# A change to a kernel

A Trainium2 kernel in raw Bass. Each change is traced through the code before it is run; then its result is given, and at the end why.

## The inputs

From the reference program:

~~~python
D_MODEL = 1024
BATCH = 1
SEQ = 512
DEPTH = 2
CHUNK = 64
Q_BLOCK = 128
D_MIX = D_MODEL
MLA_HEADS = 8
QK_NOPE = 64
QK_ROPE = 32
V_DIM = 64
Q_LORA = 256
KV_LORA = 128
ROPE_THETA = 10000.0
SGU_GROUPS = 4
SGU_GROUP_DIM = 64
SGU_WIDTH = SGU_GROUPS * SGU_GROUP_DIM
SGU_BLOCK = 128
LRU_HEADS = 4
LRU_HEAD_DIM = 64
LRU_WIDTH = LRU_HEADS * LRU_HEAD_DIM
CONV_W = 4
LRU_C = 8.0
D_IN = Q_LORA + KV_LORA + QK_ROPE + 2 * SGU_WIDTH + 2 * LRU_WIDTH
IN_SPLITS = (Q_LORA,
             Q_LORA + KV_LORA,
             Q_LORA + KV_LORA + QK_ROPE,
             Q_LORA + KV_LORA + QK_ROPE + SGU_WIDTH,
             Q_LORA + KV_LORA + QK_ROPE + 2 * SGU_WIDTH,
             Q_LORA + KV_LORA + QK_ROPE + 2 * SGU_WIDTH + LRU_WIDTH)
D_FF = 2816
N_EXPERTS = 8
TOP_K = 2
D_FF_EXPERT = 1408
N_DENSE = (DEPTH + 1) // 2
N_MOE = DEPTH // 2
NEG_INF = -1e30
kernel_name = "hybrid_mla_sgu_rglru_moe_trunk"
~~~

The reference program's inputs, by name, type and shape:

~~~text
x: float32 [1, 512, 1024]
c: float32 [1, 1024]
w_mod: float32 [2, 1024, 6144]
b_mod: float32 [2, 6144]
pre_mix_g: float32 [2, 1024]
post_mix_g: float32 [2, 1024]
w_in: float32 [2, 1024, 1440]
q_norm_g: float32 [2, 256]
w_uq: float32 [2, 256, 768]
kv_norm_g: float32 [2, 128]
w_ukv: float32 [2, 128, 1024]
sgu_ln_g: float32 [2, 256]
sgu_ln_b: float32 [2, 256]
sgu_w: float32 [2, 4, 128, 128]
sgu_b: float32 [2, 4, 128]
conv_w: float32 [2, 4, 256]
conv_b: float32 [2, 256]
lru_wa: float32 [2, 4, 64, 64]
lru_ba: float32 [2, 256]
lru_wx: float32 [2, 4, 64, 64]
lru_bx: float32 [2, 256]
lru_lambda: float32 [2, 256]
w_o: float32 [2, 1024, 1024]
pre_ffn_g: float32 [2, 1024]
post_ffn_g: float32 [2, 1024]
ffn_w_gate: float32 [1, 1024, 2816]
ffn_w_up: float32 [1, 1024, 2816]
ffn_w_down: float32 [1, 2816, 1024]
moe_router: float32 [1, 1024, 8]
moe_w_gate: float32 [1, 8, 1024, 1408]
moe_w_up: float32 [1, 8, 1024, 1408]
moe_w_down: float32 [1, 8, 1408, 1024]
~~~

## The kernel

This version passes the check below. Parts that the changes do not touch are left out, as marked.

~~~python
from contextlib import ExitStack
import numpy as np
import concourse.bass as bass
from concourse import mybir
F32 = mybir.dt.float32
F32R = mybir.dt.float32r
I32 = mybir.dt.int32
U32 = mybir.dt.uint32
ALU = mybir.AluOpType
ACT = mybir.ActivationFunctionType
AX = mybir.AxisListType
P = 128
L = 2
S = 512
T = S // P
D = 1024
KD = D // P
HEADS, NOPE, ROPE, VD = 8, 64, 32, 64
# ... lines 19 to 24 left out
FF, FFE, E = 2816, 1408, 8
NB = FFE // P
UNIT = 2048
RAWS, SPLS, MRAWS = 4, 3, 6
# ... lines 29 to 38 left out
MODC = 6 * D // 512
# ... lines 40 to 45 left out
def plan():
    units = []
    def mod(m):
        for kh in range(2):
            units.append(("mod", m // MODC, m % MODC, kh))
    for m in range(4):
        mod(m)
    for l in range(L):
# ... lines 54 to 61 left out
        if l == 0:
            m = 10
            for g, blocks in enumerate(GROUPS):
# ... lines 65 to 69 left out
                step = 3 if len(blocks) == 6 else 4
# ... lines 71 to 78 left out
UNITS = plan()
WEIGHTS = [r for r, u in enumerate(UNITS) if u[0] != "mod"]
MODS = [r for r, u in enumerate(UNITS) if u[0] == "mod"]
SB = len(WEIGHTS)
W_IN = [WEIGHTS.index(UNITS.index(("win", l, 0, 0))) for l in range(L)]
W_O = [WEIGHTS.index(UNITS.index(("wo", l, 0, 1))) for l in range(L)]
W_FF = WEIGHTS.index(UNITS.index(("gate", 0, 0, 0)))
def build(nc, a, out):
    with ExitStack() as ctx:
        place = [16512]
        def at(name, offset, shape, dt=F32):
            return nc.alloc_sbuf_tensor_at(name, shape, dt, offset=offset)
# ... lines 91 to 94 left out
        X_, RAW_, HT_, SPL_ = region(16384), region(32768), region(32768), region(49152)
        W_ = region(57856)
        x = at("x", X_, [P, T, D])
        raw = at("raw", RAW_, [P, RAWS, UNIT])
        spl = at("spl", SPL_, [P, SPLS, 2, UNIT], F32R)
        hT = at("hT", HT_, [P, 2, KD, S], F32R)
        yT = at("yT", HT_, [P, 2, KD, S], F32R)
        zq = at("zq", W_, [P, T, QKR])
        qT = at("qT", W_, [P, 3, S])
# ... lines 104 to 110 stand in the diff
        pT = at("pT", W_ + 27136, [P, T, S])
        T1 = W_ + 35328
        lt = at("lt", T1, [P, 4, 2, S])
        vb = at("vb", T1, [P, T, S])
        qb = at("qb", T1 + 8192, [P, 2, S])
        kb = at("kb", T1 + 12288, [P, 2, S])
        full = at("full", T1 + 8192, [P, 2, S])
# ... lines 118 to 120 left out
        tmpm = at("tmpm", T1, [P, 2, D])
        act = at("act", W_, [P, 2, 6, S], F32R)
        yf = at("yf", W_ + 24576, [P, T, D])
# ... lines 124 to 131 stand in the diff
        lgt = at("lgt", W_ + 42496, [P, S])
        xg = [at(f"xg{b}", W_ + 18944 * b, [P, D]) for b in range(2)]
        acte = [at(f"acte{b}", W_ + 4096 + 2048 * b, [P, 512]) for b in range(2)]
        sge = [at(f"sge{b}", W_ + 8192 + 2048 * b, [P, 512]) for b in range(2)]
# ... lines 136 to 197 left out
        modc = keep("modc", [P, 4, KD])
# ... lines 199 to 212 left out
        router = keep("router", [P, KD, E])
        iot = keep("iot", [P, MAXT])
        assert place[0] <= 229344, place[0]
        ps = ctx.enter_context(nc.psum_tensor("ps", [P, 8, 512], F32))
        tiles_dram = nc.dram_tensor("scratch", ((SCRATCH_TILES + 3) * P, D), F32).ap()
        scratch = tiles_dram[0:SCRATCH_TILES * P, :]
        def sem(name):
            return ctx.enter_context(nc.semaphore(name))
        raw_full = [sem(f"raw_full{i}") for i in range(RAWS)]
        mraw_full = [sem(f"mraw_full{i}") for i in range(MRAWS)]
        pool_read, pool_chain, xn_scale = sem("pool_read"), sem("pool_chain"), sem("xn_scale")
        mod_read, hi_ready, lo_ready, w_used, mod_ps, mod_out = map(sem, (
            "mod_read", "hi_ready", "lo_ready", "w_used", "mod_ps", "mod_out"))
        x_dma, c_dma, par_dma, lpar_dma, post_dma, zero_dma, out_dma = map(sem, (
            "x_dma", "c_dma", "par_dma", "lpar_dma", "post_dma", "zero_dma", "out_dma"))
# ... lines 228 to 235 stand in the diff
            "sw_ps", "sw_cp", "sw_ready", "bn_done", "sd_ready", "vn_ready", "mix_ps", "ysg_ready", "ysT_ps"))
        yT_hi, yT_ready = sem("yT_hi"), sem("yT_ready")
        xc_ready, gate_ps, gate_t, la_ready, ea_ready, lq_ready, lsq_ready, ylru = map(sem, (
            "xc_ready", "gate_ps", "gate_t", "la_ready", "ea_ready", "lq_ready", "lsq_ready", "ylru"))
        bd_ready, col_ps, col_ready, kr_ready, q_in, v2_ready = map(sem, (
            "bd_ready", "col_ps", "col_ready", "kr_ready", "q_in", "v2_ready"))
        qs_ready, zqn_ready, qkT_ps, att_in, v_ps, v_ready = map(sem, (
            "qs_ready", "zqn_ready", "qkT_ps", "att_in", "v_ps", "v_ready"))
        q_ps, k_ps, q_ev, k_ev, s_ps, nm_ready, exp_ready, pn_ready, pt_ps, pt_ev, o_ps = map(sem, (
            "q_ps", "k_ps", "q_ev", "k_ev", "s_ps", "nm_ready", "exp_ready", "pn_ready", "pt_ps", "pt_ev", "o_ps"))
        wo_ps, ye_free = sem("wo_ps"), sem("ye_free")
        gu_ps, silu_ready, act_mul, act_hi, act_ready, dn_ps, dn_ev = map(sem, (
            "gu_ps", "silu_ready", "act_mul", "act_hi", "act_ready", "dn_ps", "dn_ev"))
        lg_ps, msk_ready, pos_ps, gexp_in, gexp, tab_ready, scat_dma = map(sem, (
            "lg_ps", "msk_ready", "pos_ps", "gexp_in", "gexp", "tab_ready", "scat_dma"))
        lgt_ps, lgt_ready, slots_ready = sem("lgt_ps"), sem("lgt_ready"), sem("slots_ready")
        thr_ready, half_ready = sem("thr_ready"), sem("half_ready")
# ... lines 253 to 262 left out
        def src_of(u):
# ... lines 264 to 274 left out
            n, f, step = l, c, kh
            return a["ffn_w_down"][0, P * f:P * (f + step), 512 * n:512 * n + 512].rearrange(
                "(k p) n -> p k n", p=P), step, 512
        def score(i):
            bank, c0 = SCORE_AT[i]
# ... lines 280 to 285 stand in the diff
            return 4 * EW[j // 4][1] if j < 4 * len(EW) else min(2, NB - 2 * (j - 4 * len(EW))) * D
        def mod_done(m, kh):
# ... lines 288 to 509 left out
        def _(eng):
            mm = nc.tensor.matmul
            def mm3(o, lhs, rhs, start, stop):
                (lh, ll), (rh, rl) = lhs, rhs
                mm(o, lh, rh, start=start, stop=False)
                mm(o, lh, rl, start=False, stop=False)
                return mm(o, ll, rh, start=False, stop=stop)
            def unit_of(s, k, w):
                v = spl[:, s % SPLS, :, 0:k * w].rearrange("p h (k n) -> p h k n", k=k)
                return lambda kk, c0, n: (v[:, 0, kk, c0:c0 + n], v[:, 1, kk, c0:c0 + n])
            def hi_lo(t, k, c0, n):
                return t[:, 0, k, c0:c0 + n], t[:, 1, k, c0:c0 + n]
            def tr(o, i):
                return nc.tensor.transpose(o, i, ident[:])
            def mod(m, bank):
                c = m % MODC
                eng.wait_ge(*mod_done(m, 1))
                if m:
                    eng.wait_ge(mod_out, m)
                v = acc[:, m % 2, :]
                if c // 2 in (2, 5):
                    mm(ps[:, bank, :], ones[:], v, start=True, stop=True, skip_group_check=True)
                    for q in range(4):
                        b = bmod[:, m // MODC, 4 * c + q:4 * c + q + 1].to_broadcast([P, P])
                        last = mm(ps[:, bank, P * q:P * q + P], b, ident[:], start=False, stop=True,
                                  skip_group_check=True)
                else:
# ... lines 537 to 551 stand in the diff
                u = unit_of(s, 4, w)
                eng.wait_ge(lo_ready, s + 1)
                if part == 0 and kh == 0:
                    for t0 in (0, 2):
                        for kk in range(4):
                            eng.wait_ge(hT_ready, KD * 2 * l + max(kk + 1, t0 + 2))
                            for t in (t0, t0 + 1):
                                last = mm3(ps[:, t, :], u(kk, P * t, P), hi_lo(hT, kk, 0, S), kk == 0, False)
                    last.then_inc(w_used, 1)
# ... lines 561 to 563 left out
                for t in range(T):
                    if part == 1 and kh == 0 and t == 2:
                        eng.wait_ge(sw_cp, l + 1)
                    if part == 1 and kh == 0 and t == 3 and l == 0:
                        eng.wait_ge(mod_out, 5)
                    for kk in range(4):
                        k = 4 * kh + kk
                        if part == 0 and kh == 1 and t == 0:
                            eng.wait_ge(hT_ready, KD * 2 * l + k + 1)
# ... lines 573 to 575 left out
                        else:
                            last = mm3(o, u(kk, P * t, P), hi_lo(hT, k, 0, S), k == 0, k == 7)
                    if kh and t < 3:
# ... lines 579 to 588 stand in the diff
                last.then_inc(sw_ps, 1)
                in_proj(l, 1, 0)
# ... lines 591 to 630 left out
            def queries(l, h):
                n = HEADS * l + h
                if n:
# ... lines 634 to 639 stand in the diff
            def keys(l, h):
                n = HEADS * l + h
# ... lines 642 to 645 left out
                mm(ps[0:NOPE, 1, :], wukv[:, h, 0:NOPE], qT[:, 2, :], start=True, stop=True).then_inc(k_ps, 1)
            def scores(l, h):
                n = HEADS * l + h
                eng.wait_ge(q_ev, n + 1)
# ... lines 650 to 666 left out
            def values(l, h):
                n = HEADS * l + h
                eng.wait_ge(pt_ev, T * (n + 1))
# ... lines 670 to 676 left out
            def attention(l):
                for h in range(2):
# ... lines 679 to 684 stand in the diff
                    else:
                        eng.wait_ge(yT_ready, 8 * l + 4)
                        eng.wait_ge(q_ev, HEADS * (l + 1))
                        if l == 0:
                            eng.wait_ge(mod_out, 9)
                        eng.wait_ge(lo_ready, W_O[l] + 1)
                        out_tile(l, 0, 0, 0)
                        eng.wait_ge(exp_ready, T * HEADS * (l + 1))
# ... lines 693 to 702 left out
                    if l == 0 and h in MOD_AFTER:
                        eng.wait_ge(q_ev, min(h + 3, HEADS))
                        mod(MOD_AFTER[h], 0)
            def out_tile(l, n, i, t):
                u = unit_of(W_O[l] + 2 * n + i, 4, 512)
                for kk in range(4):
                    last = mm3(ps[:, 2 * t + n, :], hi_lo(yT, 4 * (1 - i) + kk, P * t, P), u(kk, 0, 512),
                               i == 0 and kk == 0, i == 1 and kk == 3)
                return last
            def out_proj(l):
# ... lines 713 to 735 stand in the diff
                            if f >= 2:
# ... lines 737 to 750 stand in the diff
                                    last.then_inc(w_used, 1)
                                elif k == KD - 1 and i == 1:
                                    last.then_inc(gu_ps, 1)
                            if b == 0 and 2 * c > blocks[0]:
                                if g:
                                    eng.wait_ge(dn_ev, 8 * g)
# ... lines 757 to 759 left out
                    eng.wait_ge(mod_out, m)
                    step = 3 if len(blocks) == 6 else 4
                    if g == 3:
                        break
                    for n in range(2):
                        for f0 in range(blocks[0], blocks[-1] + 1, step):
                            u = unit_of(s, step, 512)
                            eng.wait_ge(lo_ready, s + 1)
                            for t in range(T):
                                if downs and f0 == blocks[0]:
                                    eng.wait_ge(dn_ev, 4 * (downs - 1) + t + 1)
                                for i in range(step):
                                    f = f0 + i
                                    if t == 0 and n == 0:
                                        eng.wait_ge(act_ready, f + 1)
                                    last = mm3(ps[:, 4 + t, :], hi_lo(act, f - blocks[0], P * t, P), u(i, 0, 512),
                                               f == blocks[0], f == blocks[-1])
                                if t < 3 and f0 + step > blocks[-1]:
                                    last.then_inc(dn_ps, 1)
                            last.then_inc(w_used, 1)
                            s += 1
                            if f0 == blocks[0]:
                                if n == 0:
                                    eng.wait_ge(act_mul, blocks[-1])
                                mod(m, 0)
                                m += 1
# ... lines 786 to 811 stand in the diff
                    last = nc.tensor.transpose(ps[:, 1, E * t:E * t + E], lgt[0:E, P * t:P * t + P], ident[0:E, 0:E])
                last.then_inc(lg_ps, 1)
# ... lines 814 to 833 left out
            def item(i, h, next_pair):
# ... lines 835 to 876 left out
                for j in range(4 * len(EW), EU):
                    f0 = 2 * (j - 4 * len(EW))
                    step = min(2, NB - f0)
# ... lines 880 to 922 left out
            eng.wait_ge(xn_ready, T)
            for k in range(KD):
                if k == 7:
                    mod(3, 7)
                    eng.wait_ge(mod_out, 4)
                for t in range(T):
# ... lines 929 to 942 stand in the diff
                    route()
                    experts()
        @block.scalar
        def _(eng):
            A = nc.scalar.activation
            chain = [0]
            def link(ins):
                chain[0] += 1
                ins.then_inc(act_chain, 1)
                eng.wait_ge(act_chain, chain[0])
            def hi(s):
                r = WEIGHTS[s]
                n = size_of(UNITS[r])
                eng.wait_ge(raw_full[r % RAWS], 16 * (r // RAWS + 1))
                if s >= SPLS:
                    eng.wait_ge(w_used, s - SPLS + 1)
                A(spl[:, s % SPLS, 0, 0:n], raw[:, r % RAWS, 0:n], ACT.Copy).then_inc(hi_ready, 1)
            def root(out_, in_, scale, e):
                return A(out_, in_, ACT.Sqrt, scale=scale, bias=eps[:, e:e + 1])
            def post_stat(s, t, y, junk):
                link(A(junk, y, ACT.Square, accum_out=ss[:, t:t + 1]))
                root(rms[:, t:t + 1], ss[:, t:t + 1], 1.0 / D, 0).then_inc(pss, 1)
            def pre_stat(s, t):
                if s:
                    eng.wait_ge(x_upd, T * (s - 1) + t + 1)
                elif t == 0:
# ... lines 969 to 994 stand in the diff
                w0 = W_IN[l]
                for s in range(w0 + 2, w0 + 5):
                    hi(s)
                for j in (2, 3):
                    eng.wait_ge(*((zc_ps, 3 * l + j + 1) if j < 3 else (w_used, w0 + 2)))
# ... lines 1000 to 1002 left out
                for which in range(2):
                    for j in range(2):
                        last = A(lt[:, 1 + which, j, :], ps[:, 2 * which + j, :], ACT.Tanh, scale=0.5,
                                 bias=hb[:, which, l, j:j + 1])
# ... lines 1007 to 1067 left out
                for h in range(HEADS):
                    if h and h % 2 == 0:
                        eng.wait_ge(o_ps, HEADS * l + h)
# ... lines 1071 to 1077 left out
                        keys(h + 2)
                    if h == 0:
                        hi(W_O[l] + 2)
# ... lines 1081 to 1100 stand in the diff
                    eng.wait_ge(*w_end)
                    if f >= 2:
                        eng.wait_ge(act_mul, f - 1)
                    A(sgf[:, f % 2, :], ps[:, 2 * (f % 2), :], ACT.Silu).then_inc(silu_ready, 1)
                    eng.wait_ge(act_mul, f + 1)
                    A(act[:, 0, f % 6, :], actf[:, f % 2, :], ACT.Copy).then_inc(act_hi, 1)
                for g, blocks in enumerate(GROUPS):
# ... lines 1108 to 1114 left out
                        s += 2
                    for i in range(4 if g < 3 else 1):
                        hi(s + 2)
# ... lines 1118 to 1126 stand in the diff
                def part(i, j):
                    eng.wait_ge(mraw_full[j % MRAWS], i * (16 * EU // MRAWS) + 16 * (j // MRAWS + 1))
                    w = unit_size(j % EU)
                    for q in range(2):
                        eng.wait_ge(w_used, i * (2 * EU) + (SB + 2 * (j - SPLS) + (2 if j == 2 else q + 1)))
                        c = slice(w // 2 * q, w // 2 * q + w // 2)
                        A(spl[:, (SB + j) % SPLS, 0, D * q:D * q + w // 2], mraw[:, j % MRAWS, c], ACT.Copy).then_inc(half_ready, 1)
# ... lines 1134 to 1214 left out
            eng.dma_start(cond[:, 0, :], a["c"][0].rearrange("(p k) -> p k", k=KD)).then_inc(c_dma, 16)
# ... lines 1216 to 1221 left out
            A(colp[:], ps[:, 0, 0:2 * P].rearrange("p (a b) -> p a b", a=2)[:, :, 0:96], ACT.Copy).then_inc(col_ready, 1)
            eng.wait_ge(xn_scale, 1)
            for t in range(T):
                A(xn[:, t, :], x[:, t, :], ACT.Copy, scale=rinv[:, t:t + 1]).then_inc(xn_ready, 1)
            eng.wait_ge(col_ready, 1)
            link(A(sp[:, 0], lcol[:, 3], ACT.Abs))
            A(sp[:, 0], sp[:, 0], ACT.Exp, scale=-1.0).then_inc(sp_a, 1)
            eng.wait_ge(sp_b, 1)
# ... lines 1230 to 1240 stand in the diff
        @block.vector
        def _(eng):
            V = nc.vector
            chain = [0]
            def link(ins):
                chain[0] += 1
                ins.then_inc(dve_chain, 1)
                eng.wait_ge(dve_chain, chain[0])
# ... lines 1249 to 1251 left out
            def lo(s):
                r = WEIGHTS[s]
                n = size_of(UNITS[r])
                eng.wait_ge(hi_ready, s + 1)
                V.tensor_tensor(spl[:, s % SPLS, 1, 0:n], raw[:, r % RAWS, 0:n],
                                spl[:, s % SPLS, 0, 0:n].bitcast(F32), ALU.subtract).then_inc(lo_ready, 1)
# ... lines 1258 to 1277 left out
            def mod_evict(m, bank):
                l, c = divmod(m, MODC)
                kind, half = divmod(c, 2)
                eng.wait_ge(mod_ps, m + 1)
                if kind in (2, 5):
                    slot = 0 if kind == 2 else 1 + l
                    eng.wait_ge(post_dma, 64 if l and kind == 2 else 48)
                    g = gp[:, slot, 512 * half:512 * half + 512]
                    V.tensor_tensor(g, ps[:, bank, :], g, ALU.mult).then_inc(mod_out, 1)
                else:
                    k = slice(4 * half, 4 * half + 4)
                    dst = (modn if l else modc)[:, {0: 0, 1: 1, 3: 2, 4: 3}[kind], k]
                    ins = V.tensor_tensor(dst, ps[:, bank, 0:4], bmod[:, l, 4 * c:4 * c + 4], ALU.add)
                    if kind in (1, 4):
                        link(ins)
                        ins = V.scalar_tensor_tensor(out=dst, in0=dst, scalar=1.0, in1=gpre[:, kind // 4, l, k],
                                                     op0=ALU.add, op1=ALU.mult)
                    after(ins, mod_out, m + 1)
            def pre_tile(s, t):
                eng.wait_ge(rms_ready, T * s + t + 1)
                link(V.reciprocal(rinv[:, t:t + 1], rms[:, t:t + 1]))
                V.tensor_scalar(xn_of(s)[:, t, :], x[:, t, :], rinv[:, t:t + 1], None, ALU.mult).then_inc(
                    xn_ready, 1)
            def post_tile(s, t, y, slot, tmp):
                eng.wait_ge(pss, T * s + t + 1)
                link(V.reciprocal(rinv[:, t:t + 1], rms[:, t:t + 1]))
                link(V.scalar_tensor_tensor(out=tmp[:, t % 2, :].rearrange("p (n c) -> p n c", n=2), in0=y,
                                            scalar=rinv[:, t:t + 1],
# ... lines 1306 to 1328 stand in the diff
            def mixer(l):
                w0 = W_IN[l]
# ... lines 1331 to 1334 left out
                for j in range(2):
                    eng.wait_ge(zc_ps, 3 * l + j + 1)
# ... lines 1337 to 1456 left out
                        V.tensor_scalar(p, p, am[:, 0, h % 4, i:i + 1], None, ALU.mult).then_inc(pn_ready, 1)
                queries(0)
# ... lines 1459 to 1464 stand in the diff
                    if l == 0 and h - 1 in MOD_AFTER:
                        mod_evict(MOD_AFTER[h - 1], 0)
                    if h + 1 < HEADS:
# ... lines 1468 to 1476 left out
                    if h == 1:
                        lo(W_O[l] + 2)
                tile_lo(l, 7, 3, ps[:, 2, :])
# ... lines 1480 to 1496 stand in the diff
                    eng.wait_ge(*w_end)
                    eng.wait_ge(silu_ready, f + 1)
# ... lines 1499 to 1501 left out
                    V.tensor_tensor(act[:, 1, f % 6, :], actf[:, f % 2, :], act[:, 0, f % 6, :].bitcast(F32),
                                    ALU.subtract).then_inc(act_ready, 1)
                def down_evict(g, n, w_last):
                    for t in range(T):
                        eng.wait_ge(*((dn_ps, 6 * g + 3 * n + t + 1) if t < 3 else (w_used, w_last)))
                        o = yf[:, t, 512 * n:512 * n + 512]
                        if g:
                            V.tensor_tensor(o, ps[:, 4 + t, :], o, ALU.add).then_inc(dn_ev, 1)
                        else:
                            V.tensor_copy(o, ps[:, 4 + t, :]).then_inc(dn_ev, 1)
                for g, blocks in enumerate(GROUPS):
# ... lines 1513 to 1526 left out
                    for i in range(4):
# ... lines 1528 to 1534 left out
                            down_evict(g, 0, s)
                        if i == 2:
# ... lines 1537 to 1555 stand in the diff
                V.tensor_copy(lgt[0:E, :], ps[0:E, 0, :]).then_inc(lgt_ready, 1)
                eng.wait_ge(lg_ps, 1)
# ... lines 1558 to 1569 left out
                V.tensor_tensor(msk[:, 0:T], oh[:, 0], oh[:, 1], ALU.add).then_inc(msk_ready, 1)
# ... lines 1571 to 1726 left out
            def softplus():
                eng.wait_ge(sp_c, 1)
                link(V.tensor_scalar(sp[:, 1], sp[:, 1], 1.0, None, ALU.subtract))
                link(V.tensor_scalar(sp[:, 3], sp[:, 1], 0.0, None, ALU.is_equal))
                link(V.tensor_tensor(sp[:, 1], sp[:, 1], sp[:, 3], ALU.add))
                link(V.reciprocal(sp[:, 1], sp[:, 1]))
                link(V.tensor_tensor(sp[:, 2], sp[:, 2], sp[:, 1], ALU.mult))
                link(V.tensor_tensor(sp[:, 2], sp[:, 2], sp[:, 3], ALU.add))
                link(V.tensor_tensor(sp[:, 2], sp[:, 2], sp[:, 0], ALU.mult))
                link(V.tensor_scalar(sp[:, 3], lcol[:, 3], -1.0, 0.0, ALU.mult, ALU.max))
                link(V.tensor_tensor(sp[:, 2], sp[:, 2], sp[:, 3], ALU.add))
                link(V.tensor_scalar(nsp[:], sp[:, 2], -4.0, None, ALU.mult))
                link(V.tensor_scalar(hb[:], lcol[:, 1:3], 0.5, None, ALU.mult))
            eng.wait_ge(cond_ready, 1)
            mod_sum(0)
            eng.wait_ge(rms_ready, T)
# ... lines 1743 to 1749 left out
            after(V.tensor_scalar(sp[:, 1], sp[:, 0], 1.0, None, ALU.add), sp_b, 1)
            mod_sum(3)
# ... lines 1752 to 1769 stand in the diff
                    route()
                    experts()
# ... lines 1772 to 1790 left out
~~~

## The check

Each version is built for the chip and then run in the instruction-level simulator with its race detector on. The run must end, and the outputs must be finite and agree with the reference within bounds. A version can fail by a data race, a semaphore race, a deadlock, NaN or inf, wrong values, a read of memory that it has not written, or a refusal by the build. The simulator fills memory that was never written with NaN and refuses most reads of bytes that still belong to an earlier tile. The race detector takes semaphore waits and drains, with what follows from them, as order. Queue order serves between TensorE's matmuls and transposes, except in the row-tile case below; on another engine it does not order a compute instruction's write after an earlier compute instruction's read, whatever the distance. It also counts as data races, when nothing orders them, two engines on one PSUM bank and 32-partition quadrant, reads included; two matmuls from different row tiles of one tiling mode into one bank and quadrant; and two Pool instructions in which different Q7 cores both read or both write the same 16 partitions, the cores being counted from each operand's start partition. A wait on an engine's compute instruction covers its earlier compute instructions. Most reads of SBUF or PSUM bytes last written under another tensor's name are refused, padding included.

## Change 1, to the kernel above

~~~diff
--- before.py
+++ after.py
@@ -104,7 +104,7 @@
         wuq = at("wuq", W_ + 6656, [P, 2, HEADS, P])
         wukv = at("wukv", W_ + 6656 + 8192, [P, HEADS, NOPE + VD])
         xn = at("xn", W_ + 18944, [P, T, D])
-        xnf = at("xnf", HT_, [P, T, D])
+        xnf = at("xnf", W_ + 24576, [P, T, D])
         zuv = at("zuv", W_ + 18944, [P, T, 2 * SGU])
         zxy = at("zxy", W_ + 27136, [P, 4, S])
         pr = at("pr", W_ + 18944, [P, T, S])
@@ -124,8 +124,10 @@
         sgf = at("sgf", W_ + 40960, [P, 2, S])
         actf = at("actf", W_ + 45056, [P, 2, S])
         tmpf = at("tmpf", W_ + 49152, [P, 2, D])
+        junkf = at("junkf", W_ + 20480, [P, D])
+        stage = {s: at(f"stage{s}", o, [P, KD, 2, P]) for s, o in ((1, W_), (2, W_ + 40960))}
         mraw = at("mraw", RAW_, [P, MRAWS, UNIT])
-        hTf = at("hTf", HT_, [P, KD, S])
+        hTf = [at(f"hTf{b}", o, [P, KD // 2, S]) for b, o in enumerate((W_, W_ + 45056))]
         xgT = at("xgT0", HT_ + 16384, [P, 2, KD, P], F32R)
         xhT = at("xhT", HT_ + 16384 + 8192, [P, KD, 2, HP], F32R)
         yg = at("yg", HT_, [P, T, 2, D])
@@ -228,8 +230,8 @@
         const_ready, prow_zero, cond_ready, sp_a, sp_b, sp_c, zeros_ready, zeros2_ready = map(sem, (
             "const_ready", "prow_zero", "cond_ready", "sp_a", "sp_b", "sp_c", "zeros_ready", "zeros2_ready"))
         act_chain, dve_chain = sem("act_chain"), sem("dve_chain")
-        rms_ready, xn_ready, xT_ps, hT_hi, hT_ready, x_upd, pss = map(sem, (
-            "rms_ready", "xn_ready", "xT_ps", "hT_hi", "hT_ready", "x_upd", "pss"))
+        rms_ready, xn_ready, xT_ps, hT_hi, hT_ready, x_upd, pss, low_full = map(sem, (
+            "rms_ready", "xn_ready", "xT_ps", "hT_hi", "hT_ready", "x_upd", "pss", "low_full"))
         za_ps, zb_ps, zc_ps, zq_cp, zuv_ready, zx_cp, zy_ready = map(sem, (
             "za_ps", "zb_ps", "zc_ps", "zq_cp", "zuv_ready", "zx_cp", "zy_ready"))
         sw_ps, sw_cp, sw_ready, bn_done, sd_ready, vn_ready, mix_ps, ysg_ready, ysT_ps = map(sem, (
@@ -280,6 +282,16 @@
             return ps[:, bank, c0:c0 + P * (i + 1)]
         def xn_of(s):
             return xnf if s == 2 else xn
+        def turns(s):
+            return KD + 4 * (s - 1)
+        def turned_k(p, q):
+            return ps[:, 4 * p + q // 2, 2 * P * (q % 2):2 * P * (q % 2) + 2 * P].rearrange("p (t c) -> p t c", t=2)
+        def modulated(s, p, q):
+            if s == 3:
+                return hTf[q // 4][:, q % 4, 2 * P * p:2 * P * p + 2 * P].rearrange("p (t c) -> p t c", t=2)
+            return stage[s][:, q]
+        def half_of(h, p, k0):
+            return hT[:, h, k0:k0 + 4, 2 * P * p:2 * P * p + 2 * P].rearrange("p k (t c) -> p k t c", t=2)
         def height(b):
             return HP if b else P
         def unit_size(j):
@@ -537,15 +549,30 @@
                     for q in range(4):
                         last = mm(ps[:, bank, q:q + 1], v[:, P * q:P * q + P], ones[:, 0:1], start=True, stop=True)
                 last.then_inc(mod_ps, 1)
-            def prenorm(s):
-                if s:
-                    eng.wait_ge(x_upd, T * s)
-                for t in range(T):
-                    eng.wait_ge(xn_ready, T * s + t + 1)
-                    for k in range(KD):
-                        last = tr(ps[:, k, P * t:P * t + P], xn_of(s)[:, t, P * k:P * k + P])
-                        if t == T - 1:
-                            last.then_inc(xT_ps, 1)
+            def turn_tile(s, t):
+                eng.wait_ge(xn_ready, T * s + t + 1)
+                for k in range(KD):
+                    last = tr(turned_k(t // 2, k)[:, t % 2], xn_of(s)[:, t, P * k:P * k + P])
+                last.then_inc(xT_ps, 1)
+            def first_proj(l):
+                us = [unit_of(W_IN[l] + kh, 4, 512) for kh in range(2)]
+                for p in range(2):
+                    for kh in range(2):
+                        if p == 0:
+                            eng.wait_ge(lo_ready, W_IN[l] + kh + 1)
+                        eng.wait_ge(hT_ready, turns(2 * l) + 2 * p + kh + 1)
+                        for t in range(T):
+                            if p == 0 and kh == 1 and t == 1:
+                                for tile in (2, 3):
+                                    turn_tile(2 * l, tile)
+                            for kk in range(4):
+                                k = 4 * kh + kk
+                                last = mm3(ps[:, t, 2 * P * p:2 * P * p + 2 * P], us[kh](kk, P * t, P),
+                                           hi_lo(hT, k, 2 * P * p, 2 * P), k == 0, k == 7)
+                            if p and kh and t < 3:
+                                last.then_inc(zc_ps, 1)
+                        if p:
+                            last.then_inc(w_used, 1)
             def in_proj(l, part, kh):
                 w, bank0, done = ((512, 0, zc_ps), (512, 4, zb_ps), (QKR, 0, za_ps))[part]
                 s = W_IN[l] + 2 * part + kh
@@ -579,10 +606,12 @@
                         last.then_inc(done, 1)
                 last.then_inc(w_used, 1)
             def projections(l):
-                for kh in range(2):
-                    in_proj(l, 0, kh)
                 if l == 0:
+                    for kh in range(2):
+                        in_proj(l, 0, kh)
                     mod(4, 7)
+                else:
+                    first_proj(l)
                 eng.wait_ge(lpar_dma, 16 * 10 * (l + 1))
                 for g in range(4):
                     last = tr(ps[:, 6, P * g:P * g + P], sguw[:, g, :])
@@ -634,6 +663,8 @@
                     eng.wait_ge(q_ev, n)
                 if l == 0 and h - 3 in MOD_AFTER:
                     eng.wait_ge(mod_out, MOD_AFTER[h - 3] + 1)
+                if l and h == 2:
+                    eng.wait_ge(mod_out, L * MODC)
                 for k in range(2):
                     last = mm(ps[:, 0, :], wuq[:, k, h, :], qT[:, k, :], start=(k == 0), stop=(k == 1))
                 last.then_inc(q_ps, 1)
@@ -679,6 +710,9 @@
                     queries(l, h)
                     keys(l, h)
                 scores(l, 0)
+                if l:
+                    eng.wait_ge(q_ev, HEADS * l + 2)
+                    mod(L * MODC - 1, 0)
                 for h in range(HEADS):
                     if h + 1 < HEADS:
                         scores(l, h + 1)
@@ -713,23 +747,58 @@
                 out_tile(l, 0, 0, 3)
                 eng.wait_ge(yT_ready, 8 * (l + 1))
                 out_tile(l, 0, 0, 1).then_inc(w_used, 1)
-                for n, i in ((0, 1), (1, 0), (1, 1)):
-                    if n == 1 and i == 0:
-                        if l == 0:
-                            mod(9, 1)
-                        eng.wait_ge(pt_ev, T * HEADS * (l + 1))
-                        if l == 0:
-                            eng.wait_ge(mod_out, 10)
-                    eng.wait_ge(lo_ready, W_O[l] + 2 * n + i + 1)
-                    for t in range(T):
-                        last = out_tile(l, n, i, t)
-                        if t < 3 and i == 1:
-                            last.then_inc(wo_ps, 1)
-                    last.then_inc(w_used, 1)
+                eng.wait_ge(lo_ready, W_O[l] + 2)
+                for t in range(T):
+                    last = out_tile(l, 0, 1, t)
+                    if t < 3:
+                        last.then_inc(wo_ps, 1)
+                last.then_inc(w_used, 1)
+                if l == 0:
+                    mod(9, 1)
+                eng.wait_ge(pt_ev, T * HEADS * (l + 1))
+                if l == 0:
+                    eng.wait_ge(mod_out, 10)
+                eng.wait_ge(lo_ready, W_O[l] + 3)
+                for t in (0, 1):
+                    out_tile(l, 1, 0, t)
+                eng.wait_ge(lo_ready, W_O[l] + 4)
+                for t in (0, 1):
+                    out_tile(l, 1, 1, t).then_inc(wo_ps, 1)
+                out_tile(l, 1, 0, 2)
+                out_tile(l, 1, 0, 3).then_inc(w_used, 1)
+                turn_tile(2 * l + 1, 0)
+                out_tile(l, 1, 1, 2).then_inc(wo_ps, 1)
+                turn_tile(2 * l + 1, 1)
+                out_tile(l, 1, 1, 3).then_inc(w_used, 1)
+            def first_blocks():
+                units = [unit_of(W_FF + i, KD, 256) for i in range(2)]
+                for p in range(2):
+                    for b in range(2):
+                        steps = [(i, k) for i in range(2) for k in range(KD)]
+                        if b == 0:
+                            steps = [(i, k) for k in range(KD) for i in range(2)]
+                        for i, k in steps:
+                            if p + b + k == 0:
+                                eng.wait_ge(lo_ready, W_FF + i + 1)
+                            if b == 0 and i == 0 and k % 4 == 0:
+                                eng.wait_ge(hT_ready, turns(1) + 2 * p + k // 4 + 1)
+                            if p == 0 and b == 1 and i == 1 and k == 0:
+                                for t in (2, 3):
+                                    turn_tile(1, t)
+                            last = mm3(ps[:, 2 * b + i, 2 * P * p:2 * P * p + 2 * P], units[i](k, P * b, P),
+                                       hi_lo(hT, k, 2 * P * p, 2 * P), k == 0, k == KD - 1)
+                            if p and k == KD - 1 and b == 1:
+                                last.then_inc(w_used, 1)
+                            elif p and k == KD - 1 and i == 1:
+                                last.then_inc(gu_ps, 1)
             def dense():
                 s, m, downs = W_FF, 10, 0
                 for g, blocks in enumerate(GROUPS):
                     for c in range(blocks[0] // 2, blocks[-1] // 2 + 1):
+                        if c == 0:
+                            first_blocks()
+                            s += 2
+                            continue
                         units = [unit_of(s + i, KD, 256) for i in range(2)]
                         for b in range(2):
                             f = 2 * c + b
@@ -737,14 +806,9 @@
                                 eng.wait_ge(act_mul, f - 1)
                             if b == 0 and 2 * c == blocks[0] and g:
                                 eng.wait_ge(mod_out, m)
-                            steps = [(i, k) for i in range(2) for k in range(KD)]
-                            if f == 0:
-                                steps = [(i, k) for k in range(KD) for i in range(2)]
-                            for i, k in steps:
+                            for i, k in [(i, k) for i in range(2) for k in range(KD)]:
                                 if b == 0 and k == 0:
                                     eng.wait_ge(lo_ready, s + i + 1)
-                                if f == 0 and i == 0:
-                                    eng.wait_ge(hT_ready, KD + max(k + 1, 2))
                                 last = mm3(ps[:, 2 * b + i, :], units[i](k, P * b, P), hi_lo(hT, k, 0, S),
                                            k == 0, k == KD - 1)
                                 if k == KD - 1 and b == 1:
@@ -786,26 +850,35 @@
                         downs += 1
                 eng.wait_ge(act_mul, FF // P)
                 eng.wait_ge(dn_ev, 4 * downs)
-                for t in range(T):
-                    for n in range(2):
-                        u = unit_of(s + n, step, 512)
-                        if t == 0:
-                            eng.wait_ge(lo_ready, s + n + 1)
-                        for i in range(step):
-                            if t == 0 and n == 0:
-                                eng.wait_ge(act_ready, blocks[i] + 1)
-                            last = mm3(ps[:, 2 * t + n, :], hi_lo(act, i, P * t, P), u(i, 0, 512),
-                                       i == 0, i == step - 1)
-                        if t == 3:
-                            last.then_inc(w_used, 1)
-                        elif n == 1:
-                            last.then_inc(dn_ps, 1)
-                eng.wait_ge(dn_ev, 4 * downs + 1)
-                mod(m, 0)
+                def last_down(n, t):
+                    u = unit_of(s + n, step, 512)
+                    if t == 0:
+                        eng.wait_ge(lo_ready, s + n + 1)
+                    for i in range(step):
+                        if t == 0 and n == 0:
+                            eng.wait_ge(act_ready, blocks[i] + 1)
+                        last = mm3(ps[:, 2 * t + n, :], hi_lo(act, i, P * t, P), u(i, 0, 512), i == 0, i == step - 1)
+                    return last
+                for t in (0, 1):
+                    last_down(0, t)
+                for t in (0, 1):
+                    last_down(1, t).then_inc(dn_ps, 1)
+                last_down(0, 2)
+                last_down(0, 3).then_inc(w_used, 1)
+                turn_tile(2, 0)
+                last_down(1, 2).then_inc(dn_ps, 1)
+                turn_tile(2, 1)
+                last_down(1, 3).then_inc(w_used, 1)
             def route():
-                for k in range(KD):
-                    eng.wait_ge(hT_ready, KD * 3 + k + 1)
-                    last = mm(ps[0:E, 0, :], router[:, k, :], hTf[:, k, :], start=(k == 0), stop=(k == KD - 1))
+                for p in range(2):
+                    eng.wait_ge(hT_ready, turns(3) + p + 1)
+                    eng.wait_ge(hT_hi, turns(3) + p + 1)
+                    for k in range(KD):
+                        last = mm(ps[0:E, 0, 2 * P * p:2 * P * p + 2 * P], router[:, k, :],
+                                  hTf[k // 4][:, k % 4, 2 * P * p:2 * P * p + 2 * P], start=(k == 0), stop=(k == KD - 1))
+                    if p == 0:
+                        for t in (2, 3):
+                            turn_tile(3, t)
                 last.then_inc(lgt_ps, 1)
                 eng.wait_ge(lgt_ready, 1)
                 for t in range(T):
@@ -929,14 +1002,10 @@
                     last = tr(ps[:, k, P * t:P * t + P], xn[:, t, P * k:P * k + P])
                 last.then_inc(xT_ps, 1)
             for l in range(L):
-                if l:
-                    eng.wait_ge(mod_out, L * MODC)
-                    prenorm(2 * l)
                 projections(l)
                 latents(l)
                 attention(l)
                 out_proj(l)
-                prenorm(2 * l + 1)
                 if l == 0:
                     dense()
                 else:
@@ -969,26 +1038,49 @@
                     eng.wait_ge(x_dma, 16)
                 link(A(xn_of(s)[:, t, :], x[:, t, :], ACT.Square, accum_out=ss[:, t:t + 1]))
                 root(rms[:, t:t + 1], ss[:, t:t + 1], 1.0 / D, 0).then_inc(rms_ready, 1)
-            def update(s, tile):
-                for t in range(T):
-                    tile(t)
-                    if t:
-                        pre_stat(s + 1, t - 1)
-                pre_stat(s + 1, T - 1)
-            def prenorm(s):
+            def rest_of_half(s, p):
                 c = modn if s >= 2 else modc
                 b = 2 * (s % 2)
+                eng.wait_ge(xT_ps, turns(s) + 2 * p + 2)
+                if p == 0:
+                    eng.wait_ge(mod_out, MODC * (s // 2) + (4 if s % 2 == 0 else 10))
+                elif s < 3:
+                    eng.wait_ge(hT_ready, turns(s) + 2)
+                if s % 2 and p == 0:
+                    eng.wait_ge(w_used, W_O[s // 2] + 4)
+                for q in range(4, KD):
+                    ins = A(modulated(s, p, q), turned_k(p, q), ACT.Identity, scale=c[:, b + 1, q:q + 1],
+                            bias=c[:, b, q:q + 1])
+                if s == 3:
+                    ins.then_inc(hT_hi, 1)
+                    return
+                link(ins)
+                eng.wait_ge(low_full, 2 * (s - 1) + p + 1)
+                for k0 in (0, 4):
+                    A(half_of(0, p, k0), stage[s][:, k0:k0 + 4], ACT.Copy).then_inc(hT_hi, 1)
+            def boundary(s, post, split_next):
+                for t in (0, 1):
+                    post(t)
+                for t in (0, 1):
+                    pre_stat(s + 1, t)
+                split_next()
+                post(2)
+                rest_of_half(s + 1, 0)
+                post(3)
+                for t in (2, 3):
+                    pre_stat(s + 1, t)
+                rest_of_half(s + 1, 1)
+            def prenorm():
                 for q in range(KD):
-                    eng.wait_ge(xT_ps, KD * (s + 1) if s == 2 else KD * s + q + 1)
+                    eng.wait_ge(xT_ps, q + 1)
                     if q == 0:
-                        eng.wait_ge(mod_out, MODC * (s // 2) + (4 if s % 2 == 0 else 10))
+                        eng.wait_ge(mod_out, 4)
                     if q % 2:
                         if q > 1:
-                            eng.wait_ge(hT_ready, KD * s + q - 1)
-                        A(full[:, 1, :], ps[:, q, :], ACT.Identity, scale=c[:, b + 1, q:q + 1],
-                          bias=c[:, b, q:q + 1])
-                    A(hT[:, 0, q, :], ps[:, q, :], ACT.Identity, scale=c[:, b + 1, q:q + 1],
-                      bias=c[:, b, q:q + 1]).then_inc(hT_hi, 1)
+                            eng.wait_ge(hT_ready, q - 1)
+                        A(full[:, 1, :], ps[:, q, :], ACT.Identity, scale=modc[:, 1, q:q + 1], bias=modc[:, 0, q:q + 1])
+                    A(hT[:, 0, q, :], ps[:, q, :], ACT.Identity, scale=modc[:, 1, q:q + 1],
+                      bias=modc[:, 0, q:q + 1]).then_inc(hT_hi, 1)
             def tile_hi(k, bank):
                 A(yT[:, 0, k, :], ps[:, bank, :], ACT.Copy).then_inc(yT_hi, 1)
             def mixer(l):
@@ -1081,20 +1173,20 @@
                 eng.wait_ge(o_ps, HEADS * (l + 1))
                 tile_hi(3, 2)
                 hi(W_O[l] + 3)
-                if l == 0:
-                    for i in range(2):
-                        hi(W_FF + i)
-                else:
-                    for j in range(2):
-                        eng.wait_ge(mraw_full[j], 16)
-                        eng.wait_ge(w_used, SB + j - SPLS + 1)
-                        for q in range(2):
-                            c = slice(D * q, D * q + D)
-                            A(spl[:, (SB + j) % SPLS, 0, c], mraw[:, j, c], ACT.Copy).then_inc(half_ready, 1)
+                def split_next(j):
+                    if l == 0:
+                        hi(W_FF + j)
+                        return
+                    eng.wait_ge(mraw_full[j], 16)
+                    eng.wait_ge(w_used, SB + j - SPLS + 1)
+                    for q in range(2):
+                        c = slice(D * q, D * q + D)
+                        A(spl[:, (SB + j) % SPLS, 0, c], mraw[:, j, c], ACT.Copy).then_inc(half_ready, 1)
                 def tile(t):
                     eng.wait_ge(*((wo_ps, 6 * l + 4 + t) if t < 3 else (w_used, W_O[l] + 4)))
                     post_stat(2 * l, t, ps[:, 2 * t:2 * t + 2, :], xn[:, t, :].rearrange("p (n c) -> p n c", n=2))
-                update(2 * l, tile)
+                split_next(0)
+                boundary(2 * l, tile, lambda: split_next(1))
             def dense():
                 s, f = W_FF, 0
                 def evict(w_end):
@@ -1118,9 +1210,8 @@
                         s += 1
                 def tile(t):
                     eng.wait_ge(dn_ev, 24 + t + 1)
-                    post_stat(1, t, yf[:, t, :], xnf[:, t, :])
-                update(1, tile)
-                hi(s + 2)
+                    post_stat(1, t, yf[:, t, :], junkf[:])
+                boundary(1, tile, lambda: hi(s + 2))
             def experts():
                 eng.wait_ge(gexp_in, 1)
                 A(ge[:, 0, :], ge[:, 0, :], ACT.Exp).then_inc(gexp, 1)
@@ -1230,11 +1321,10 @@
             A(sp[:, 2], sp[:, 1], ACT.Ln).then_inc(sp_c, 1)
             for i in range(2):
                 hi(i)
+            prenorm()
             for l in range(L):
-                prenorm(2 * l)
                 mixer(l)
                 if l == 0:
-                    prenorm(1)
                     dense()
                 else:
                     experts()
@@ -1306,23 +1396,55 @@
                                             in1=gp[:, slot, :].rearrange("p (n c) -> p n c", n=2),
                                             op0=ALU.mult, op1=ALU.mult))
                 V.tensor_tensor(x[:, t, :], x[:, t, :], tmp[:, t % 2, :], ALU.add).then_inc(x_upd, 1)
-            def prenorm(s):
+            def low_of_half(s, p):
                 c = modn if s >= 2 else modc
                 b = 2 * (s % 2)
+                eng.wait_ge(xT_ps, turns(s) + 2 * p + 2)
+                if s == 3 and p == 0:
+                    eng.wait_ge(w_used, W_O[1] + 4)
+                for q in range(4):
+                    ins = V.tensor_scalar(modulated(s, p, q), turned_k(p, q), c[:, b + 1, q:q + 1], c[:, b, q:q + 1],
+                                          ALU.mult, ALU.add)
+                ins.then_inc(hT_ready if s == 3 else low_full, 1)
+            def lo_of_half(s, p, k0):
+                eng.wait_ge(hT_hi, turns(s) + 2 * p + k0 // 4 + 1)
+                V.tensor_tensor(half_of(1, p, k0), stage[s][:, k0:k0 + 4], half_of(0, p, k0).bitcast(F32),
+                                ALU.subtract).then_inc(hT_ready, 1)
+            def boundary(s, post, split_next, ready=None):
+                for t in (0, 1):
+                    if ready:
+                        ready(t)
+                    post(t)
+                for t in (0, 1):
+                    pre_tile(s + 1, t)
+                split_next()
+                if ready:
+                    ready(2)
+                low_of_half(s + 1, 0)
+                if s < 2:
+                    lo_of_half(s + 1, 0, 0)
+                post(2)
+                if s < 2:
+                    lo_of_half(s + 1, 0, 4)
+                if ready:
+                    ready(3)
+                post(3)
+                for t in (2, 3):
+                    pre_tile(s + 1, t)
+                low_of_half(s + 1, 1)
+                if s < 2:
+                    for k0 in (0, 4):
+                        lo_of_half(s + 1, 1, k0)
+            def prenorm():
                 for q in range(KD):
-                    eng.wait_ge(*((xT_ps, KD * s + q + 1) if s == 3 else (hT_hi, KD * s + q + 1)))
-                    o = hTf[:, q, :] if s == 3 else full[:, q % 2, :]
-                    if s < 3 and q and q % 2 == 0:
-                        eng.wait_ge(hT_ready, KD * s + q - 1)
-                    if s == 3 or q % 2 == 0:
-                        ins = V.tensor_scalar(o, ps[:, q, :], c[:, b + 1, q:q + 1], c[:, b, q:q + 1],
-                                              ALU.mult, ALU.add)
-                    if s == 3:
-                        ins.then_inc(hT_ready, 1)
-                        continue
+                    eng.wait_ge(hT_hi, q + 1)
+                    if q and q % 2 == 0:
+                        eng.wait_ge(hT_ready, q - 1)
                     if q % 2 == 0:
-                        link(ins)
-                    V.tensor_tensor(hT[:, 1, q, :], o, hT[:, 0, q, :].bitcast(F32), ALU.subtract).then_inc(hT_ready, 1)
+                        link(V.tensor_scalar(full[:, 0, :], ps[:, q, :], modc[:, 1, q:q + 1], modc[:, 0, q:q + 1],
+                                             ALU.mult, ALU.add))
+                    V.tensor_tensor(hT[:, 1, q, :], full[:, q % 2, :], hT[:, 0, q, :].bitcast(F32),
+                                    ALU.subtract).then_inc(hT_ready, 1)
             def tile_lo(l, i, k, src):
                 eng.wait_ge(yT_hi, 8 * l + i + 1)
                 V.tensor_tensor(yT[:, 1, k, :], src, yT[:, 0, k, :].bitcast(F32), ALU.subtract).then_inc(yT_ready, 1)
@@ -1459,6 +1581,8 @@
                 lo(W_O[l])
                 queries(1)
                 maxima(0)
+                if l:
+                    mod_evict(L * MODC - 1, 0)
                 lo(W_O[l] + 1)
                 normalise(0)
                 for h in range(HEADS):
@@ -1480,17 +1604,19 @@
                 lo(W_O[l] + 3)
                 if l == 0:
                     mod_evict(9, 1)
-                if l == 0:
-                    for i in range(2):
-                        lo(W_FF + i)
-                else:
-                    for j in range(2):
-                        o = spl[:, (SB + j) % SPLS]
-                        for q in range(2):
-                            c = slice(D * q, D * q + D)
-                            eng.wait_ge(half_ready, 2 * j + q + 1)
-                            V.tensor_tensor(o[:, 1, c], mraw[:, j, c], o[:, 0, c].bitcast(F32), ALU.subtract).then_inc(
-                                lo_ready, 1)
+                def split_next(j):
+                    if l == 0:
+                        lo(W_FF + j)
+                        return
+                    o = spl[:, (SB + j) % SPLS]
+                    for q in range(2):
+                        c = slice(D * q, D * q + D)
+                        eng.wait_ge(half_ready, 2 * j + q + 1)
+                        V.tensor_tensor(o[:, 1, c], mraw[:, j, c], o[:, 0, c].bitcast(F32), ALU.subtract).then_inc(
+                            lo_ready, 1)
+                split_next(0)
+                boundary(2 * l, lambda t: post_tile(2 * l, t, ps[:, 2 * t:2 * t + 2, :], 0, tmpm),
+                         lambda: split_next(1))
             def dense():
                 s, f, m, downs = W_FF, 0, 10, 0
                 def evict(w_end):
@@ -1537,19 +1663,15 @@
                             mod_evict(m - 1, 0)
                     down_evict(g, 1, s)
                 lo(s + 2)
-                for t in range(T + 2):
-                    if t < T:
-                        eng.wait_ge(*((dn_ps, 18 + t + 1) if t < 3 else (w_used, s + 2)))
-                        o = yf[:, t, :].rearrange("p (n c) -> p n c", n=2)
-                        V.tensor_tensor(o, ps[:, 2 * t:2 * t + 2, :], o, ALU.add).then_inc(dn_ev, 1)
-                    if t == T - 1:
-                        mod_evict(m - 1, 0)
-                    if 1 <= t <= T:
-                        eng.wait_ge(dn_ev, 24 + t)
-                        post_tile(1, t - 1, yf[:, t - 1, :].rearrange("p (n c) -> p n c", n=2), 1, tmpf)
-                    if t >= 2:
-                        pre_tile(2, t - 2)
-                lo(s + 3)
+                def tile(t):
+                    return yf[:, t, :].rearrange("p (n c) -> p n c", n=2)
+                def add(t):
+                    eng.wait_ge(*((dn_ps, 18 + t + 1) if t < 3 else (w_used, s + 2)))
+                    V.tensor_tensor(tile(t), ps[:, 2 * t:2 * t + 2, :], tile(t), ALU.add).then_inc(dn_ev, 1)
+                def post(t):
+                    eng.wait_ge(dn_ev, 24 + t + 1)
+                    post_tile(1, t, tile(t), 1, tmpf)
+                boundary(1, post, lambda: lo(s + 3), add)
             def route():
                 V.memset(msk[:, T, :], 0.0)
                 eng.wait_ge(lgt_ps, 1)
@@ -1752,18 +1874,11 @@
             mod_evict(2, 7)
             lo(0)
             mod_evict(3, 7)
+            prenorm()
+            lo(1)
+            softplus()
             for l in range(L):
-                prenorm(2 * l)
-                if l == 0:
-                    lo(1)
-                    softplus()
                 mixer(l)
-                for t in range(T):
-                    post_tile(2 * l, t, ps[:, 2 * t:2 * t + 2, :], 0, tmpm)
-                    if t:
-                        pre_tile(2 * l + 1, t - 1)
-                pre_tile(2 * l + 1, T - 1)
-                prenorm(2 * l + 1)
                 if l == 0:
                     dense()
                 else:
~~~

### Trace

1. Hunks in order.
 - `xnf` moves to W_+24576..40960.
 - New `junkf` at 20480..24576, `stage[1]` at 0..8192, `stage[2]` at 40960..49152, and `hTf` split into 0..8192 and 45056..53248 (all from W_).
 - New semaphore `low_full`, and helpers `turns`, `turned_k`, `modulated`, `half_of`.
 - PE: `turn_tile`, `first_proj`, mod 23 moved into `attention(1)`, `out_proj` reordered, `first_blocks`, `last_down`, `route` in two halves.
 - ACT and DVE: `rest_of_half`, `low_of_half`, `lo_of_half`, `boundary`, `split_next`. The old `prenorm` stays for s=0 only.

2. Bytes of `xnf`. `yf` has the same address and shape, so tile t of each covers the same 4096 bytes. Does `xnf[t]` get written while `yf[t]` is still read? `pre_stat(2,t)` waits `x_upd` 4+t+1. In `post_tile`, the instruction reading `y` is linked before the `x_upd` add, and ACT's Square of `yf[t]` precedes `pss`, which DVE awaited. PE then reads `xnf[t]` after `pre_tile` has written all of it. Each tile is therefore handed over separately.

3. `junkf` lies on `act[:,1,4:6]` (12288+8192=20480). The last group uses `f % 6` = 0..3, as its step of 4 shows. Group 2's readers precede, on PE, the matmuls counted by `dn_ps` 19, which precede `dn_ev` 25, which `tile` awaits. This is free space.

4. `stage[2]`: q 0..3 cover `sgf`, q 4..7 cover `actf`. DVE writes the first part and ACT the second. DVE's reads of `actf` and ACT's reads of `sgf` precede `act_ready`/`act_mul`, then PE's downs, then `xT_ps`. `stage[1]` covers `qT` and part of `wuq`; their PE readers precede the transposes counted in `xT_ps`.

5. Counters. `turns(1..3)` = 8, 12, 16.
 - `xT_ps`: 8 from s=0, then 4 per prenorm; the half waits are 10 and 12 for s=1.
 - `hT_hi`: 8, then two per half gives 12 and 16; s=3 adds one per half, 17 and 18.
 - `hT_ready`: DVE's `lo_of_half` gives 12 and 16, then `low_of_half(3,p)` gives 17 and 18; `route` waits 17 and 18 on both.
 - `low_full`: `2*(s-1)+p+1` = 1, 2, 3, 4.
 - `wo_ps`: three after n=0, then t=0,1,2 reach 6l+4..6l+6. `dn_ps` 19..21.
 - `w_used`: `first_proj` two, `first_blocks` two (b=1, i=0,1 at p=1), `last_down` two. `gu_ps` one for f=0.
 All equal the old totals.

6. `boundary(0)` by hand. PE: out_tile t=0,1 finish (banks 0..3), then (1,0,2) and (1,0,3) with `w_used` W_O+3, then `turn_tile(1,0)` into banks 0..3. Do post readers still hold these banks? `xn_ready` 5 comes only after DVE's `post(0)` and `post(1)`; ACT's Squares were awaited through `pss`. The removed `x_upd` wait is thereby replaced for banks 0..3. Banks 4..7 get tiles 2,3 under `xn_ready` 7, issued after `post(3)`. It is replaced there too.

7. Evicting halves: p=0 has DVE on banks 0,1 and ACT on 2,3; p=1 has 4,5 and 6,7. The Trainium skill states that two engines in one bank and quadrant collide, reads included. DVE's `post(2)` is on banks 4,5, apart from ACT's banks 2,3, and PE's last write, bank 7, is covered for ACT by `w_used` W_O+4. PE's `first_blocks` enters bank 0 after `hT_ready` 9, which follows `hT_hi` 9, which follows ACT's linked evictions and `low_full`. All readers of 0..3 are finished.

8. Stage reuse. ACT's p=1 writes to q 4..7 wait `hT_ready` turns+2, after DVE read p=0. DVE's p=1 writes to q 0..3 follow its wait on `hT_hi` turns+2 in `lo_of_half(s,0,4)`, by which ACT has copied k 0..3. DVE's own earlier reads are covered by the links in `post(3)`. ACT's own upper writes are linked before its copies. DVE reading its own lower writes is covered by low_full → ACT → hT_hi. Nothing rests on queue order.

9. Does the order deadlock? At s=1, PE reaches `turn_tile(1,1)`; DVE gives `xn_ready` 6 after `pre_tile(1,1)`, needing ACT's `pre_stat`. ACT's earlier `split_next(0)` needs `w_used` W_O+2, already given if the dense units follow wo directly. `split_next(1)` needs W_O+3, raised before the turn. DVE's `lo_of_half(1,0,0)` needs `hT_hi` 9, which needs `low_full` 1, given just before, and `w_used` W_O+4, raised after `turn_tile(1,1)`. PE then waits for tiles 2,3 inside `first_blocks`; DVE's `post(3)` does not depend on that point. No cycle.

10. `boundary(1)`. `ready(2)` waits `dn_ps` 21, raised between `turn_tile(2,0)` and `(2,1)`; the former needs `xn_ready` 9, given before. ACT's `post(2)` needs `dn_ev` 27, from `ready(2)`, ahead of DVE's `low_of_half`. `hi(s+2)` in the closure needs `last_down(0,3)`'s increment, raised before `turn_tile(2,0)`. PE's kh=1 wait of 14 comes from `lo_of_half(2,0,4)`, independent of tiles 2,3. This closes too.

11. Accumulation. `first_proj` p=0 leaves groups open in banks 0..3 across kh, with the transposes going to 4..7. p=1 starts in the other columns of the same banks and clears the bits there, but p=0's groups have ended. `first_blocks` and `route` likewise finish p=0 before p=1 starts. In `out_proj`, the groups open during the turns are banks 5 and 7, outside 0..3. No partial sum is lost.

12. Mod 23. PE waits `q_ev` HEADS+2, so bank 0 is drained of queries 0 and 1; `queries(1,2)` waits `mod_out` 24. DVE has done `queries(1)` and `maxima(0)` before `mod_evict(23,0)`. It is kind 5, needing `gp` slot 2 only at the last post. The modulation for s=3 needs `mod_out` 22, which ACT waits on. The producer of `acc` is left out.

13. `hTf` in layer 1: the first half covers `qT`/`wuq`, the second 45056..53248 lies above `tmpm` (end 43520) and `lgt` (end 44544). Writers wait `w_used` W_O[1]+4. PE's route waits for both writers, and its bank 0 use follows DVE's reads of it. `mraw` slots 4,5 overlay HT_, no longer holding `hTf`, which only relaxes that space.

14. Operands: `half_of` gives three free dims, of which t and c are contiguous; `stage` slices are wholly contiguous. Two [P,1] fp32 scalars share a dtype; one PSUM input each. The skill's layout fits the three free dims.

15. Weighing: no fault follows from the printed lines. The riskiest access is the shared `stage` written by two engines and reused by p=1; `hT_ready` turns+2 and `hT_hi` turns+2 close it. Remaining risk is in DMA and Pool waits left out that may name old `hT_ready` or `xT_ps` counts. The forecast is that the version will pass.

Verdict before the run: it passes the check (chance of passing: 77 in 100).

### Result

The version passed the check. It also gave the right result on a Trainium2 chip.

## Why change 1 passed

A near version deadlocked:

~~~text
DeadlockException: Deadlock detected!
simulate(): machine quiescent with 45 timeline(s) still parked — deadlock:
  core 0 I-1035: parked on SemWait { wait: SyncWait { sync_type: semaphore, id: 141, ant_name: Some("x_upd"), wait_mode: sem_ge_imm, wait_value: Some(8), wait_reg: None }, receive_overhead_ns: 8 }
  core 0 I-373: parked on SemWait { wait: SyncWait { sync_type: semaphore, id: 115, ant_name: Some("lo_ready"), wait_mode: sem_ge_imm, wait_value: Some(49), wait_reg: None }, receive_overhead_ns: 0 }
[cut]
~~~

From that version to this one:

~~~diff
--- before.py
+++ after.py
@@ -1411,10 +1411,14 @@
                 V.tensor_tensor(half_of(1, p, k0), stage[s][:, k0:k0 + 4], half_of(0, p, k0).bitcast(F32),
                                 ALU.subtract).then_inc(hT_ready, 1)
-            def boundary(s, post, split_next):
+            def boundary(s, post, split_next, ready=None):
                 for t in (0, 1):
+                    if ready:
+                        ready(t)
                     post(t)
                 for t in (0, 1):
                     pre_tile(s + 1, t)
                 split_next()
+                if ready:
+                    ready(2)
                 low_of_half(s + 1, 0)
                 if s < 2:
@@ -1423,4 +1427,6 @@
                 if s < 2:
                     lo_of_half(s + 1, 0, 4)
+                if ready:
+                    ready(3)
                 post(3)
                 for t in (2, 3):
@@ -1659,10 +1665,12 @@
                 lo(s + 2)
                 def tile(t):
+                    return yf[:, t, :].rearrange("p (n c) -> p n c", n=2)
+                def add(t):
                     eng.wait_ge(*((dn_ps, 18 + t + 1) if t < 3 else (w_used, s + 2)))
-                    y = yf[:, t, :].rearrange("p (n c) -> p n c", n=2)
-                    V.tensor_tensor(y, ps[:, 2 * t:2 * t + 2, :], y, ALU.add).then_inc(dn_ev, 1)
+                    V.tensor_tensor(tile(t), ps[:, 2 * t:2 * t + 2, :], tile(t), ALU.add).then_inc(dn_ev, 1)
+                def post(t):
                     eng.wait_ge(dn_ev, 24 + t + 1)
-                    post_tile(1, t, y, 1, tmpf)
-                boundary(1, tile, lambda: lo(s + 3))
+                    post_tile(1, t, tile(t), 1, tmpf)
+                boundary(1, post, lambda: lo(s + 3), add)
             def route():
                 V.memset(msk[:, T, :], 0.0)
~~~

The tightest place is `boundary(1, …)`, where ACT and DVE exchange semaphores in both directions. ACT's `post(2)` waits `dn_ev` 24 + 2 + 1 = 27 and stands before `rest_of_half(2, 0)`, which raises `hT_hi` to 13. DVE's `lo_of_half(2, 0, 0)` waits for that 13 and stands before its own `post(2)`. Here `ready(2)` makes the tile 2 add, and so `dn_ev` 27, ahead of `low_of_half`. ACT can pass `post(2)`, and `low_full` 3 then lets it copy the halves.

In the near version, DVE's tile 2 add was inside the callback run as `post(2)`, after `lo_of_half`. ACT would wait for `dn_ev` 27 from DVE while DVE waits for `hT_hi` 13 from ACT. The rule is from the code: an increment must not stand, on its engine, behind a wait that needs that same increment.

The printed message shows only `x_upd` 8 and `lo_ready` 49. `x_upd` 8 is raised by the layer's tile 3 post, which DVE never reached; both are likely waiters behind the cycle, whose pair the cut message does not name. `ready(3)` runs directly before `post(3)`, where its add already stood, and breaks no cycle of its own: ACT's wait for 28 follows `rest_of_half(2, 0)`.

The trace in hindsight. The forecast was right. Step 10 decided it: "`post(2)` needs `dn_ev` 27, from `ready(2)`, ahead of DVE's `low_of_half`", the line missing from the near version.

Step 10 is false in "from `lo_of_half(2,0,4)`, independent of tiles 2,3": DVE issues `post(2)` before that call, and it waits `pss` 4 + 2 + 1 = 7. No cycle follows, as ACT gives 7 after `dn_ev` 27.

Step 4 is false in "ACT's reads of `sgf`": the printed Silu line has ACT write `sgf`, and what ACT reads is `actf`, in the copy that raises `act_hi`. Its conclusion is not harmed. Step 5's "All equal the old totals" holds for `wo_ps`, `dn_ps`, `w_used` and `gu_ps` only: `xT_ps`, `hT_hi` and `hT_ready` now end at 20, 18 and 18, where they ended at 32, 24 and 32.

Step 9 leaned on unprinted unit order ("if the dense units follow wo directly"), step 12 on the unseen producer of `acc`. Step 15's doubt about left-out DMA and Pool waits is settled for this run: none failed.

To carry over. When two engines' tail work is interleaved by halves, follow each cross-engine wait to the instruction that raises it, and check that on its own engine that instruction stands before any wait needing the waiter's later result.
